# A change to a kernel

A Trainium2 kernel in raw Bass. Each change is traced through the code before it is run; then its result is given, and at the end why.

## The inputs

From the reference program:

~~~python
D_MODEL = 1024
BATCH = 1
SEQ = 256
DEPTH = 2
GRID_W = 64
CTX_LEN = 256
HEAD_DIM = 64
N_HEADS_A = 8
N_KV_A = 2
N_HEADS_B = 8
N_HEADS_C = 8
N_KV_C = 2
MIX_WIDTH = HEAD_DIM * (N_HEADS_A + N_HEADS_B + N_HEADS_C)
Q_BLOCK = 128
NB_ROWS = 8
NB_COLS = 16
WINDOW = 128
ROPE_THETA = 10000.0
EPS = 1e-6
IN_SIZES = (
    N_HEADS_A * HEAD_DIM, N_KV_A * HEAD_DIM, N_KV_A * HEAD_DIM,
    N_HEADS_B * HEAD_DIM, N_HEADS_B * HEAD_DIM, N_HEADS_B * HEAD_DIM,
    N_HEADS_C * HEAD_DIM, N_KV_C * HEAD_DIM, N_KV_C * HEAD_DIM,
    MIX_WIDTH,
)
IN_WIDTH = sum(IN_SIZES)
NSA_HEADS = 8
NSA_KV_GROUPS = 2
NSA_REP = NSA_HEADS // NSA_KV_GROUPS
CMP_LEN = 32
CMP_STRIDE = 16
CMP_HIDDEN = 128
SEL_BLOCK = 64
SEL_TOPK = 16
WINDOW_2 = 512
MOBA_HEADS = 8
MOBA_BLOCK = 256
MOBA_TOPK = 3
D_FF = 2816
NEG = -1e30
TINY = 1e-30
FORCE_BONUS = 1e4
NSA_WIDTH = NSA_HEADS * HEAD_DIM
NSA_KV_WIDTH = NSA_KV_GROUPS * HEAD_DIM
MOBA_WIDTH = MOBA_HEADS * HEAD_DIM
def setup_inputs(seed=0):
    out = dict(first_inputs(seed))
    for name, value in second_inputs(seed + 1).items():
        if name != "x":
            out[name + "_2"] = value
    return out
def setup_inputs(seed=0):
    import zlib
    import numpy as np
    out = dict(_drawn_inputs(seed))
    spreads = {}
    factors = {'q_norm_a': 8.0,
     'k_norm_a': 8.0,
     'rpb_b': 8.0,
     'sink_c': 8.0,
     'ffn1_norm_2': 8.0,
     'mix_norm_2': 8.0,
     'cmpk_pos_2': 8.0,
     'cmpv_pos_2': 12.953,
     'ffn2_norm_2': 8.0,
     'final_norm_2': 31.999}
    for name, (base, spread) in spreads.items():
        noise = np.random.default_rng([zlib.crc32(name.encode()), seed]).standard_normal(out[name].shape)
        drawn = base * np.exp(spread * noise) if base else spread * noise
        out[name] = __import__('jax').numpy.asarray(drawn.astype(out[name].dtype))
    for name, factor in factors.items():
        out[name] = (out[name] * factor).astype(out[name].dtype)
    return out
~~~

## The kernel

This version passes the check below. Parts that the changes do not touch are left out, as marked.

~~~python
from contextlib import ExitStack
from dataclasses import asdict, dataclass
import numpy as np
import concourse.bass as bass
from concourse import mybir
F32 = mybir.dt.float32
F32R = mybir.dt.float32r
ACT = mybir.ActivationFunctionType
ALU = mybir.AluOpType
AX = mybir.AxisListType
P = 128
D = 1024
# ... lines 13 to 65 left out
def block1_stages(l):
    ctx = l == 0
    nq = 4 if ctx else 2
# ... lines 69 to 76 left out
    def turn(m):
        return Stage("turn" + m, l, turns=0 if m == "B" else nq + 2)
# ... lines 79 to 84 left out
            qkv("A"), gate("A"), turn("A"), attn("A"),
            qkv("B"), wout("A"), gate("B"), turn("B"), attn("B"),
            qkv("C"), wout("B"), gate("C"), turn("C"), attn("C"), wout("C")]
def block2_stages():
    down = Stage("down1", 0, panels=DOWN_PANELS, steps=4, ticks=DOWN_PANELS + 3)
    return [Stage("up1", 0, panels=FT, steps=FT, ticks=FT), down,
            Stage("norm2", 0, norms=1, xtiles=8),
            Stage("cmp_kv", 0, panels=1, steps=1, ticks=1, turns=2),
            Stage("nsa_g", 0, panels=1, steps=1, ticks=1), Stage("nsa_q", 0, panels=2, steps=1, ticks=2, tiles=1),
            Stage("nsa_kv", 0, panels=4, steps=4, ticks=4, tiles=1),
            Stage("moba_qkv", 0, panels=6, steps=3, ticks=6, tiles=3),
            Stage("turn_nsa", 0, turns=4), Stage("cmp_attn", 0, cmps=1),
            Stage("turn_moba", 0, turns=4),
            Stage("attn", 0, panels=2 * D // PW, ticks=2 * D // PW, units=24, groups=12, pairs=8),
            Stage("merge", 0, panels=D // PW, steps=D // PW, ticks=D // PW, merges=4),
            Stage("out", 0, panels=4, steps=4, ticks=4),
            Stage("norm3", 0, norms=1, xtiles=8), Stage("up2", 0, panels=FT, steps=FT, ticks=FT),
            Stage("down2", 0, panels=DOWN_PANELS, steps=4, ticks=DOWN_PANELS + 3),
            Stage("next_norm", 0, norms=1, xtiles=8)]
def plan():
    one = {}
    at = dict.fromkeys(COUNTED, 0)
    for l in range(LAYERS):
        for s in block1_stages(l):
            s.at = dict(at)
            one[s.name, l] = s
            uses = asdict(s)
            for c in COUNTED:
                at[c] += uses[c]
    at["norms"] += 1
    two = {}
    start = dict(at)
    for s in block2_stages():
        s.at = dict(at)
        two[s.name] = s
        uses = asdict(s)
        for c in COUNTED:
            at[c] += uses[c]
    per_layer = {c: at[c] - start[c] for c in COUNTED}
    return one, two, start, per_layer
ONE, TWO, START2, PER_LAYER = plan()
def tick_tables():
    of_panel, of_step = {}, {}
    for s in [*ONE.values(), *TWO.values()]:
        p, q, t = s.at["panels"], s.at["steps"], s.at["ticks"]
        if s.name.startswith("down"):
            ends = sorted({*DOWN_STEP_ENDS, *((i + 1) * NB for i in range(DOWN_PANELS))})
            for i in range(DOWN_PANELS):
                of_panel[p + i] = t + ends.index((i + 1) * NB) + 1
            for i, e in enumerate(DOWN_STEP_ENDS):
                of_step[q + i] = t + ends.index(e) + 1
            assert len(ends) == s.ticks
            continue
        for i in range(s.panels):
            of_panel[p + i] = t + (i + 1) * s.ticks // s.panels
        for i in range(s.steps):
            of_step[q + i] = t + -(-(i + 1) * s.ticks // s.steps)
    return of_panel, of_step
PANEL_TICK, STEP_TICK = tick_tables()
ADA_SET = {s.at["panels"] + r for s in ONE.values() if s.name.startswith(("ada", "attn")) for r in range(s.panels)}
NSA_G = TWO["nsa_g"].at["panels"]
PLAIN = {NSA_G, TWO["nsa_kv"].at["panels"] + 1, TWO["nsa_kv"].at["panels"] + 3}
UNSPLIT = ADA_SET | PLAIN
def split_index(n):
    return n - sum(a < n for a in UNSPLIT)
def raw_index(n):
    return n - sum(a < n for a in PLAIN)
RAWS = [n for n in range(START2["panels"], START2["panels"] + PER_LAYER["panels"]) if n not in PLAIN]
SPLITS = [n for n in range(START2["panels"] + PER_LAYER["panels"] + 4) if n not in UNSPLIT]
def qkv_places(mixer, j):
    if mixer == "B":
        return [((Q1, K1, V1)[j // 2], (j % 2) * PW, 0, PW)]
    return [(Q1, j * PW, 0, PW)] if j < 2 else [(K1, 0, 0, P), (V1, 0, P, P)]
def bcast(ap, axis, n):
    dims = [list(d) for d in ap.ap]
    return bass.AP(ap.tensor, ap.offset, dims[:axis] + [[0, n]] + dims[axis:])
ROPED2 = 2 * LAYERS
def turn_slots(m, nq):
    if m == "B":
        slots = [[], [], [], []]
# ... lines 165 to 172 stand in the diff
ENTRY = LAYERS
RESTS = 3
DVE_START2, DVE_LAYER = 191, 77
POOL_ENTRY = 7
PANELS = START2["panels"] + LAYERS * PER_LAYER["panels"]
SPARE = 2
assert START2["panels"] % 2 == 0 and PER_LAYER["panels"] % 2 == 0
assert START2["steps"] % 2 == 0 and PER_LAYER["steps"] % 2 == 0
CONST = {}
_at = 0
for _name, _n in (("ones", P), ("sel", 2), ("eps", 1), ("ident", P),
                  ("cos1", TT * HD), ("sin1", TT * HALF), ("nsin1", TT * HALF),
                  ("cos2", TT * HALF), ("sin2", TT * HALF), ("nsin2", TT * HALF),
                  ("cosc", HALF), ("sinc", HALF), ("nsinc", HALF),
                  ("cmp_add", TT * NCMP), ("cmp_keep", TT * NCMP), ("head_of", NH), ("fold", 32), ("mask", 448), ("window", 5 * P)):
    CONST[_name] = (_at, _at + _n)
    _at += _n
NCONST = _at
NKEPT, NMASK = CONST["mask"][0], CONST["mask"][1] - CONST["mask"][0]
BIASES = 2 * 512
NFIRST = CONST["eps"][1]
SMALL1 = {"norm_w": (0, 8), "ada_b": (8, 32), "qn": (32, 96), "kn": (96, 160), "sink": (160, 168)}
NSMALL1 = 168
SMALL2 = {"n1": (0, 8), "n2": (8, 16), "n3": (16, 24), "pos": (24, 56), "w2k": (56, 120), "w2v": (120, 184),
          "n1_next": (184, 192)}
NSMALL2 = 192
NSMALLG = 16 + 2 * KT
Q1, K1, V1 = 0, 2048, 4096
Q2, KC2, KS2, VS2, M2 = 0, 1024, 1536, 2048, 2560
PT0 = 0
def program(nc, ctx, xin, smallg, small1, small2, consts, rpb, weights, out):
    def sb(name, cols, dt=F32):
        return ctx.enter_context(nc.sbuf_tensor(name, [P, cols], dt))
    def sem(name):
        return ctx.enter_context(nc.semaphore(name))
    raw = sb("raw_panels", 2 * PAN)
    whi = sb("panels_hi", 2 * PAN, F32R)
    wlo = sb("panels_lo", 2 * PAN, F32R)
    xT = sb("xT", KT * 2 * T)
    NACT = 2048 + FT * T
    acts = sb("acts", 2 * NACT, F32R)
    ahi, alo = acts[:, 0:NACT], acts[:, NACT:2 * NACT]
    tok = sb("token_major", 3 * 2048)
    work = sb("work", 2560)
    qT = sb("qT_split", 2 * 2048, F32R)
    kT = sb("kT_split", 2 * 2048, F32R)
    gates = sb("gates", 2048)
    bias = sb("near_bias", BIASES + 5 * P)
    cst = sb("consts_sb", NKEPT)
    sm1 = sb("small1_sb", LAYERS * NSMALL1)
    sm2all = sb("small2_layers", LAYERS * NSMALL2)
    sm2 = sb("small2_sb", NSMALL2)
    smg = sb("smallg_sb", NSMALLG)
    mod = sb("modulation", LAYERS * 48)
    moda = sb("modulation_scale", LAYERS * 16)
    rs = sb("token_scale", T)
    rcol = sb("token_scale_columns", 2)
    warm = sb("table_scratch", 1)
    stats = sb("softmax_stats", 8 * 8)
    maskr = sb("masks_rounded", NMASK, F32R)
    hstat = sb("head_stats", 40)
    gT = sb("branch_gates", 48)
    cmpw = sb("cmp_work", 256)
    csil = sb("silu_c", KT * 32)
    cstat = sb("cmp_stats", 16)
    pcT = gates[:, 1280:1280 + T]
    vblk = gates[:, 1536:1536 + 4 * P]
    kcp = sb("cmp_keys", 2 * 4 * NCMP, F32R)
    glu = sb("cmp_hidden", 32 + P)
    kct = sb("cmp_keys_tok", 2 * P)
    psum = ctx.enter_context(nc.psum_tensor("bank", [P, 8 * 512], F32))
    banks = [psum[:, i * 512:(i + 1) * 512] for i in range(8)]
    def const(name, rows=slice(0, P)):
        a, b = CONST[name]
        return cst[rows, a:b]
    ident, ones, eps = const("ident"), const("ones"), const("eps")
    loaded = [sem(f"panel_loaded{i}") for i in range(2)]
    hi_ready, lo_ready = sem("panel_hi_ready"), sem("panel_lo_ready")
    tick, tile_done = sem("pe_panel_or_step_done"), sem("token_tile_projected")
    freed = sem("projection_banks_freed")
# ... lines 253 to 694 left out
    def _(act):
# ... lines 696 to 707 left out
        def round_panel(n):
            round_half(n, 0)
            round_half(n, 1)
# ... lines 711 to 721 left out
        def modulate_first(k, n):
# ... lines 723 to 738 left out
            round_panel(n + 1)
# ... lines 740 to 782 left out
        def attention(blk, mixer, with_ctx, st):
            steps, pairs = attention_plan(blk, mixer, with_ctx)
            g0, p0 = st.at["groups"], st.at["pairs"]
            late = late_gate(mixer, st.layer) if blk == 1 else 0
# ... lines 787 to 845 left out
        for l in range(LAYERS):
            wctx = l == 0
            nq = 4 if wctx else 2
# ... lines 849 to 859 left out
            for m in MIX1:
                def qkv(m):
                    st = ONE["qkv" + m, l]
                    s, tiles = st.at["steps"] - 1, st.at["tiles"]
                    for j in range(st.panels):
                        n = st.at["panels"] + j
                        if j in pairs_of(m):
                            round_panel(n + 2)
                            continue
                        s += 1
                        if j - 1 in pairs_of(m):
# ... lines 871 to 873 left out
                            if m == "B" and j < 4:
# ... lines 875 to 882 left out
                                round_panel(n + 2)
# ... lines 884 to 891 left out
                            round_panel(n + 2)
# ... lines 893 to 896 left out
                        if m == "A" and j < 2:
                            round_panel(n + 2)
# ... lines 899 to 912 left out
                        if m == "C":
                            round_panel(n + 2)
# ... lines 915 to 926 left out
                def wout(m):
                    st = ONE["wout" + m, l]
                    for q in range(4):
# ... lines 930 to 948 left out
                        if q % 2:
                            n = st.at["panels"] + q // 2 + 2
                            round_panel(n)
# ... lines 952 to 956 left out
                def gate(m):
                    st = ONE["gate" + m, l]
                    b = ONE["turn" + m, l].at["turns"]
                    slots = turn_slots(m, nq)
                    for j in range(2):
                        n, s = st.at["panels"] + j, st.at["steps"] + j
                        for kind, tt in slots[2 * j] + slots[2 * j + 1] * j:
# ... lines 964 to 967 left out
                        for c in range(1 if j and late_gate(m, l) else 2):
# ... lines 969 to 971 left out
                        for kind, tt in slots[1] if j == 0 else ():
                            turns_hi(b, *((q_turned(0, tt), HD ** -0.5) if kind == "q" else (k_turned(0, m, tt),)))
                            b += 1
                        if j == 0:
                            round_panel(n + 2)
# ... lines 977 to 988 left out
        for layer in range(LAYERS):
# ... lines 990 to 1040 left out
            q0, kv0, m0 = (TWO[x].at["panels"] for x in ("nsa_q", "nsa_kv", "moba_qkv"))
            round_panel(q0)
# ... lines 1043 to 1052 left out
            act.activation(gate_rows, step_banks(s)[0], ACT.Copy).then_inc(freed, 1)
            round_panel(q0 + 1)
            def tokens(name, c):
                st = TWO[name]
                s, n = st.at["steps"] + c, st.at["panels"] + 2 * c + (2 if name == "nsa_kv" else 1)
                if name == "nsa_kv":
                    act.wait_ge(freed, now(freed, s + 2))
                else:
                    act.wait_ge(freed, now(freed, s))
                for tt in range(TT):
                    act.wait_ge(*((tick, now(tick, PANEL_TICK[n])) if tt else (tile_done, now(tile_done, st.at["tiles"] + c + 1))))
                    bank, scale = step_banks(s)[tt], rcol[:, tt:tt + 1]
                    if name == "nsa_q":
                        e = act.activation(tok[:, Q2 + tt * 512:Q2 + (tt + 1) * 512], bank[:, :], ACT.Identity, scale=scale)
                    elif name == "nsa_kv":
                        dst = tok[:, KS2:KS2 + 1024].rearrange("p (c t w) -> p c t w", c=2, t=2)[:, :, tt, :]
                        e = act.activation(dst.rearrange("p c (j w) -> p c j w", j=2),
                                           bank[:, :].rearrange("p (j c w) -> p c j w", j=2, c=2), ACT.Identity, scale=scale)
                    else:
                        a = M2 + tt * 1536 + c * 512
                        e = act.activation(tok[:, a:a + 512], bank[:, :], ACT.Identity, scale=scale)
                e.then_inc(freed, 1)
            def compress_out(j):
                s = TWO["nsa_kv"].at["steps"] + 2 * j + 1
                begin(s)
                act.activation(compress_rows(j), step_banks(s)[0][:, 0:P], ACT.Copy).then_inc(freed, 1)
            def compress_gelu(j):
                act.wait_ge(folded, now(folded, j + 2))
                dst, src = glu[:, 0:32], step_banks(TWO["nsa_kv"].at["steps"] + 2 * j + 1)[1][:, 0:32]
                if j == 1:
                    dst = glu[:, 32:32 + P].rearrange("p (g r c) -> p g r c", g=2, r=4)
                    src = bcast(src.rearrange("p (g c) -> p g c", g=2), 2, 4)
                act.activation(dst, src, ACT.Gelu_apprx_tanh).then_inc(fold_out, 1)
            round_panel(kv0)
            b = st.at["turns"]
            x2 = gates[:, 0:4 * 272].rearrange("p (k t) -> p k t", k=4)
            for tt in range(TT):
                src = tile4(turn_bank(b)[:, :], 4)
                o = 1 - tt
                turns(b, (x2[0:HD, :, tt * P:(tt + 1) * P], src[0:HD]),
                      (x2[HD:P, :, tt * P - tt:tt * P + P - 1], src[HD:P, :, o:P]))
                b += 1
            act.wait_ge(folded, now(folded, 1))
            for tt in range(TT):
                e = act.activation(gT[:, tt * 24:(tt + 1) * 24], step_banks(TWO["nsa_g"].at["steps"])[1][:, tt * 24:(tt + 1) * 24],
                                   ACT.Sigmoid, scale=rcol[:, tt:tt + 1])
            e.then_inc(fold_out, 1)
            tokens("nsa_q", 0)
            round_panel(kv0 + 2)
            begin(TWO["nsa_kv"].at["steps"])
            act.sem_inc(freed, 1)
            compress_out(0)
            round_panel(m0)
            tokens("nsa_kv", 0)
            compress_out(1)
            compress_gelu(0)
            b = TWO["turn_nsa"].at["turns"]
            round_panel(m0 + 1)
            act.wait_ge(cm_pe, now(cm_pe, 1))
            act.activation(kct[0:32, 0:HD], banks[7][0:32, 0:HD], ACT.Copy).then_inc(cm_act, 1)
            compress_gelu(1)
            round_panel(m0 + 2)
            for tt in range(TT):
                turns_hi(b, q_turned(0, tt), HD ** -0.5)
                b += 1
            tokens("moba_qkv", 0)
            round_panel(m0 + 3)
            for tt in range(TT):
                turns_hi(b, k_turned(0, "nsa", tt))
                b += 1
            act.wait_ge(cm_pe, now(cm_pe, 2))
            act.activation(cmp_keys_part(0, 0), cmp_keys_from(0), ACT.Copy)
            act.activation(cmp_keys_part(0, 1), cmp_keys_from(1), ACT.Copy).then_inc(cm_act, 1)
            round_panel(m0 + 4)
            tokens("moba_qkv", 1)
            round_panel(m0 + 5)
            act.wait_ge(cm_dve, now(cm_dve, 3))
            act.activation(cmpw[:, :], cmpw[:, :], ACT.Exp).then_inc(cm_act, 1)
            b = TWO["turn_moba"].at["turns"]
            for tt in range(TT):
# ... lines 1133 to 1141 stand in the diff
            st = TWO["merge"]
            for j in range(4):
                act.wait_ge(merge_scaled, now(merge_scaled, 2 * j + 2))
                for c in range(2):
                    g = merge_gate_place(2 * j + c)
                    act.activation(g, g, ACT.Sigmoid).then_inc(merge_gate, 1)
                round_half(st.at["panels"] + j + 2, 0)
                act.wait_ge(merged, now(merged, st.at["merges"] + j + 1))
                act.activation(ahi[:, H2 + 2048 + j * 512:H2 + 2048 + (j + 1) * 512],
                               work[:, (j % 2) * 1024 + 512:(j % 2) * 1024 + 1024], ACT.Copy).then_inc(mhi_ready, 1)
                round_half(st.at["panels"] + j + 2, 1)
            st = TWO["out"]
            for j in range(4):
                if j < RESTS:
                    residual_rest(st.at["steps"] + j, 1.0)
                round_half(st.at["panels"] + j + 2, 0)
                act.wait_ge(freed, now(freed, st.at["steps"] + j + 1))
                norm_hi(small("n3"), (2 * j, 2 * j + 1))
                round_half(st.at["panels"] + j + 2, 1)
            norm_root(TWO["norm3"].at["norms"])
            up(TWO["up2"], FT)
            down(TWO["down2"], small("n1_next"))
            k = TWO["next_norm"].at["norms"]
            if layer < LAYERS - 1:
                norm_root(k)
            else:
                act.wait_ge(suma_done, now(suma_done, k))
                root(cstat[:, 8:12], banks[7][:, 0:4])
            Place.layer = None
    @block.vector
    def _(dve):
        chain = Chain(dve_chain)
        Place.layer = Place.turn = None
        def split_half(n, h):
            if n in UNSPLIT:
                return
            dve.wait_ge(hi_ready, now(hi_ready, 2 * split_index(n) + h + 1))
            a, b = h * PAN // 2, (h + 1) * PAN // 2
            dve.tensor_tensor(slot_lo(n, a, b), raw_of(n, a, b),
                              slot_hi(n, a, b).bitcast(F32), ALU.subtract).then_inc(lo_ready, 1)
        def split_panel(n):
            split_half(n, 0)
            split_half(n, 1)
        def begin(s):
            dve.wait_ge(tick, now(tick, STEP_TICK[s]))
            dve.wait_ge(freed, now(freed, s))
        def inverse(dst, k):
            dve.wait_ge(std_ready, now(std_ready, k))
            return dve.reciprocal(dst, dst)
        def second_norm(k):
            st = ONE["wout" + MIX1[-1], 0]
            n = st.at["panels"] + 3
            def normed(kt):
                half = x_normed(kt)[:, 0:T]
                dve.tensor_tensor(half, half, banks[7][:, 0:T], ALU.mult).then_inc(tile_ready, 1)
            def latents_lo(kt):
                dve.wait_ge(xhi_ready, 8 * k + kt + 1)
                i = 48 + kt * 2
                dve.scalar_tensor_tensor(act_x(alo, 1, kt, 0, T), x_normed(kt)[:, 0:T], mod[:, i:i + 1],
                                         act_x(ahi, 1, kt, 0, T).bitcast(F32), ALU.add, ALU.subtract).then_inc(x_split, 1)
            scaled_c(2, 0, 3)
            scaled_c(3, 0, 4)
            inverse(cstat[:, 0:4], 3).then_inc(inv_cols, 1)
            dve.wait_ge(xl_ready, KT)
            dve.wait_ge(scale_rows, 1)
            normed(0)
            normed(1)
            latents_lo(0)
            normed(2)
            latents_lo(1)
            begin(st.at["steps"] + 3)
            residual_c(3, 1).then_inc(freed, 1)
            latents_lo(2)
            normed(4)
            latents_lo(3)
            normed(6)
            latents_lo(4)
            scaled_c(2, 1, st.at["steps"] + 3)
            scaled_c(3, 1, st.at["steps"] + 4)
            inverse(cstat[:, 4:8], 4).then_inc(inv_cols, 1)
# ... lines 1222 to 1308 left out
        def attention(blk, mixer, with_ctx, st):
            steps, pairs = attention_plan(blk, mixer, with_ctx)
            g0, p0 = st.at["groups"], st.at["pairs"]
            late = late_gate(mixer, st.layer) if blk == 1 else 0
# ... lines 1313 to 1316 left out
            for i in range(len(steps) + 6):
                j = i - 4
                if 0 <= j < len(steps) and steps[j].last:
# ... lines 1320 to 1327 left out
                    elif blk == 1:
# ... lines 1329 to 1469 left out
        for l in range(LAYERS):
# ... lines 1471 to 1488 left out
            def head_norm(j, split=None):
# ... lines 1490 to 1492 left out
                if split is not None and not wctx:
                    split_half(split, 0)
# ... lines 1495 to 1500 left out
                if split is not None:
                    split_half(split, 0 if wctx else 1)
# ... lines 1503 to 1511 left out
                if split is not None and wctx:
                    split_half(split, 1)
# ... lines 1514 to 1535 left out
            def rotate(j):
                if j == 2:
                    rope_tiles(K1, 0, 2, dup=True)
                elif j is not None:
# ... lines 1540 to 1583 left out
            def gate(m):
                b = ONE["turn" + m, l].at["turns"]
                slots = turn_slots(m, nt)
                for j in range(2):
                    for kind, tt in slots[2 * j] + slots[2 * j + 1]:
# ... lines 1589 to 1594 left out
                    if j == 0 and late_gate(m, l):
                        split_panel(n)
                    if j == 1 and not late_gate(m, l):
# ... lines 1598 to 1658 left out
        for layer in range(LAYERS):
# ... lines 1660 to 1725 left out
            def rotate(tt, what):
# ... lines 1727 to 1730 left out
                elif what == "nsa_k":
# ... lines 1732 to 1737 left out
            q0, kv0, m0 = (TWO[x].at["panels"] for x in ("nsa_q", "nsa_kv", "moba_qkv"))
# ... lines 1739 to 1761 left out
            split_panel(m0)
# ... lines 1763 to 1766 left out
            split_panel(m0 + 1)
# ... lines 1768 to 1771 left out
            split_panel(m0 + 2)
            for tt in range(TT):
                turns_lo(b + tt, b + tt - 2, q_turned(0, tt), q_turned(1, tt), HD ** -0.5)
            split_panel(m0 + 3)
# ... lines 1776 to 1784 left out
            split_panel(m0 + 4)
# ... lines 1786 to 1794 left out
            split_panel(m0 + 5)
# ... lines 1796 to 1820 left out
            split_panel(m0 + 6)
# ... lines 1822 to 1866 left out
    def _(pe):
# ... lines 1868 to 1896 left out
        def feature_major_rest(n, bank, m, rhs, inputs=None, blocks=range(NB)):
# ... lines 1898 to 1954 left out
        def warming(n, bank=banks[5], source=work[:, 2048:2560]):
# ... lines 1956 to 1969 left out
        def token_sums(bank, squares, ready, steps, done=None):
# ... lines 1971 to 1999 left out
        def attention(blk, mixer, with_ctx, st, ahead):
            steps, pairs = attention_plan(blk, mixer, with_ctx)
            g0, p0 = st.at["groups"], st.at["pairs"]
            late = late_gate(mixer, st.layer) if blk == 1 else 0
# ... lines 2004 to 2096 left out
        for l in range(LAYERS):
# ... lines 2098 to 2120 left out
                            warming(2 if j == 2 else 3, banks[2])
                        ada_panel(j, banks[5 + j % 2])
                    if t:
                        pe.wait_ge(pair_ready, t)
                    for j in (2 * t, 2 * t + 1):
                        pe.wait_ge(freed, st.at["steps"] + j + 1)
                        r, c = ROWS0 + (j % 2) * PW, 4 * (t + 4 * (j % 2))
                        o = to_columns(tok[:, r:r + PW], banks[4][:, c:c + 4])
                    o.then_inc(pair_cols, 1)
                    if t:
                        first_products(2 * t - 2)
                        first_products(2 * t - 1)
                first_products(KT - 2)
                first_products(KT - 1).then_inc(tick, 1)
            else:
                over_rows_of_tokens(banks[5], 0)
                warming(2, banks[4], squares_a(0))
            def qkv(m):
                st = ONE["qkv" + m, l]
                s = st.at["steps"] - 1
                for j in range(st.panels):
                    n = st.at["panels"] + j
                    if j in pairs_of(m):
                        tiles = token_tiles(m, j, wctx)
                        pair = [step_banks(s + 1 + tt // 2)[tt % 2] for tt in range(tiles)]
                        near = near_tiles(j, wctx)[1:3] if m == "B" and j < 4 else None
                        token_half(n, 0, pair, 1, s + 1, done=(0, 1) if j == 0 else (), near=near)
                        token_half(n + 1, 1, pair, 1, s + 1, near=near)
                        s += tiles // 2
                        continue
                    if j - 1 in pairs_of(m):
                        continue
                    s += 1
                    if m == "A" and j == 0 and wctx:
                        continue
                    take(s)
                    full = qkv_places(m, j)[0][0] != Q1 or wctx
                    dst = [step_banks(s)[tt // 2][:, (tt % 2) * PW:(tt % 2 + 1) * PW] for tt in range(4 if full else 2)]
                    if m == "A" and j == 0:
                        for kt in range(KT):
                            if kt == 3:
                                token_sums(banks[4], squares_b, (accb_ready, sqb_ready), (0, 3), sumb_done)
                            if kt == 5:
                                pe.wait_ge(inva_ready, 1)
                                over_rows_of_tokens(banks[5], 1)
                            need(n, kt // 4)
                            pe.wait_ge(x_split, 8 * k + kt + 1)
                            wh, wl = wblock(n, kt)
                            for tt, d in enumerate(dst):
                                xh, xl = (act_x(x, 1, kt, tt * P, (tt + 1) * P) for x in (ahi, alo))
                                o = mm3(d, xh, xl, wh, wl, kt == 0 and tt % 2 == 0, kt == KT - 1)
                    else:
                        for tt, d in enumerate(dst):
                            if m == "A" and j == 2 and tt == 2 and not wctx:
                                pe.wait_ge(ctx_split, KT)
                            o = token_major(n, d, 1, tt)
                    o.then_inc(tick, 1)
            def qkv_ahead(m, k):
                st = ONE["qkv" + m, l]
                s = st.at["steps"]
                tiles = {0: (0,), 1: (1,)}.get(k, ()) if m == "B" or not wctx else {1: (0, 1)}.get(k, ())
                for tt in tiles:
                    if tt == 0:
                        take(s)
                    if m == "B":
                        feature_quarter(st.at["panels"], 0, 0, step_banks(s)[tt], tt, *near_tiles(0, wctx)[1:3])
                        continue
                    token_quarter(st.at["panels"], 0, 0, step_banks(s)[tt], tt, 1)
            def turn_tile(m, kind, tt, b):
                if kind == "q":
                    a = Q1 + tt * 512
                    turn(b, [tok[:, a + i * P:a + (i + 1) * P] for i in range(4)])
                else:
                    turn(b, [work[:, 1024 + t * 256 + g * P:1024 + t * 256 + (g + 1) * P]
                             for g in range(2) for t in (2 * tt, 2 * tt + 1)])
            def gate(m):
                st = ONE["gate" + m, l]
                b = ONE["turn" + m, l].at["turns"]
                slots = turn_slots(m, nt)
                for j in range(2):
# ... lines 2201 to 2211 stand in the diff
                            pe.wait_ge(consts_in, 32)
                        if slots[2 * j + c] and b == ONE["turn" + m, l].at["turns"]:
                            if m != "B":
                                pe.wait_ge(q_roped, 2 * l + (1 if m == "A" else 2))
                            pe.wait_ge(freed, now(freed, ONE["qkv" + m, l].at["steps"] + ONE["qkv" + m, l].steps))
                            if ONE["attn" + m, l].at["pairs"] >= 1:
                                pe.wait_ge(omul, now(omul, ONE["attn" + m, l].at["pairs"]))
                        for kind, tt in slots[2 * j + c]:
                            if kind == "k" and m != "B":
                                pe.wait_ge(roped, 2 * l + (1 if m == "A" else 2))
                            turn_tile(m, kind, tt, b)
                            b += 1
                        if split:
                            feature_major(n, step_banks(s)[c][:, 0:w], c,
                                          lambda b: (act_x(ahi, 1, b, 0, w), act_x(alo, 1, b, 0, w)),
                                          range(4, NB), begins=False).then_inc(tick, 1)
            def wout_product(m, j, c, e, kt):
                st = ONE["wout" + m, l]
                n, s = st.at["panels"] + j, st.at["steps"] + 2 * j + c
                a = kt * 512 + (2 * c + e) * P
                need(n, (a + P - 1) // (PAN // 2))
                ux = [x[:, U1 + kt * 512:U1 + kt * 512 + w] for x in (ahi, alo)]
                return mm3(step_banks(s)[e][:, 0:w], slot_hi(n, a, a + P), slot_lo(n, a, a + P), *ux, kt == 0, kt == 3)
            def wout_tile(kt, halves, done=()):
                st, at = ONE["woutC", l], ONE["attnC", l]
                for c in halves:
                    if c in done:
                        continue
                    if kt == 0:
                        take(st.at["steps"] + c)
                    pe.wait_ge(usplit, at.at["pairs"] + (NPAIR if wctx else 0) + kt + 1)
                    for e in range(2):
                        o = wout_product("C", 0, c, e, kt)
                    if kt == 3:
                        o.then_inc(tick, 1)
            def wout_ahead(k):
                if k == 0 and not wctx:
                    wout_tile(0, (0,))
                if k == 1 and not wctx:
                    wout_tile(1, (0,))
                    wout_tile(0, (1,))
                    wout_tile(1, (1,))
                if k == 1 and wctx:
                    wout_tile(0, (0, 1))
            def wout(m):
                st = ONE["wout" + m, l]
                at = ONE["attn" + m, l]
                if m != "C":
                    pe.wait_ge(usplit, at.at["pairs"] + at.pairs)
                if m == "C":
                    for kt in range(4):
                        wout_tile(kt, range(2), () if kt > 1 or kt and wctx else range(2))
                for j in range(2):
                    n = st.at["panels"] + j
                    for c in range(2):
                        if m == "C" and j == 0:
                            continue
                        s = st.at["steps"] + 2 * j + c
                        take(s)
                        if m == "C" and wctx and j + c == 2:
                            pe.wait_ge(mod_ready, 2)
                            for part in range(2):
                                for e in range(2):
                                    for kt in range(4):
                                        a = kt * 512 + (2 + e) * P
                                        need(n, (a + P - 1) // (PAN // 2))
                                        ux = [x[:, U1 + kt * 512 + part * T:U1 + kt * 512 + (part + 1) * T] for x in (ahi, alo)]
                                        o = mm3(step_banks(s)[part][:, e * T:(e + 1) * T], slot_hi(n, a, a + P), slot_lo(n, a, a + P),
                                                *ux, kt == 0 and e == 0, kt == 3)
                                        if (part, e, kt) == (0, 1, 0):
                                            token_sums(banks[6], squares_a, (acca_ready, sqa_ready), (0,))
                                        if (part, e, kt) == (1, 0, 1):
                                            token_sums(banks[6], squares_a, (acca_ready, sqa_ready), (2,))
                                        if (part, e, kt) == (1, 0, 3):
                                            token_sums(banks[6], squares_a, (acca_ready, sqa_ready), (3,), suma_done)
                                        if (part, e, kt) == (1, 1, 2):
                                            over_rows_of_tokens(banks[7], 0)
                                if part == 0:
                                    o.then_inc(last_latents, 1)
                            o.then_inc(tick, 1)
# ... lines 2292 to 2522 left out
def weight_stream(a):
# ... lines 2524 to 2537 left out
    for l in range(LAYERS):
        w_in, w_out = a["w_in"][l], a["w_out"][l]
        gate0 = w_in.shape[1] - 3 * hb
        def qkv(m):
            for j in range(QKV_PANELS[m]):
# ... lines 2543 to 2545 left out
                elif j - 1 not in pairs_of(m):
# ... lines 2547 to 2686 left out
    both = np.concatenate([a["x"][0].T.reshape(KT, P, T), a["ctx"][0].T.reshape(KT, P, T)], 2)
# ... lines 2688 to 2698 left out
~~~

## The check

Each version is built for the chip and then run in the instruction-level simulator with its race detector on. The run must end, and the outputs must be finite and agree with the reference within bounds. A version can fail by a data race, a semaphore race, a deadlock, NaN or inf, wrong values, a read of memory that it has not written, or a refusal by the build. The simulator fills memory that was never written with NaN and refuses most reads of bytes that still belong to an earlier tile. The race detector takes semaphore waits and drains, with what follows from them, as order. Queue order serves between TensorE's matmuls and transposes, except in the row-tile case below; on another engine it does not order a compute instruction's write after an earlier compute instruction's read, whatever the distance. It also counts as data races, when nothing orders them, two engines on one PSUM bank and 32-partition quadrant, reads included; two matmuls from different row tiles of one tiling mode into one bank and quadrant; and two Pool instructions in which different Q7 cores both read or both write the same 16 partitions, the cores being counted from each operand's start partition. A wait on an engine's compute instruction covers its earlier compute instructions. Most reads of SBUF or PSUM bytes last written under another tensor's name are refused, padding included.

## Change 1, to the kernel above

~~~diff
--- before.py
+++ after.py
@@ -165,8 +165,10 @@
     elif m == "C":
         slots = [[("q", 2), ("q", 3)], [("k", 0), ("k", 1)], [("q", 0), ("q", 1)], []]
         slots = slots if nq == 4 else [slots[2], slots[1], [], []]
+    elif nq == 4:
+        slots = [[], [("q", 0), ("q", 1)], [("k", 0), ("k", 1), ("q", 2), ("q", 3)], []]
     else:
-        slots = [[], [("q", 0), ("q", 1)], [("k", 0), ("k", 1), ("q", 2), ("q", 3)], []]
+        slots = [[], [("q", 0), ("q", 1)], [], [("k", 0), ("k", 1)]]
     return [[x for x in slot if x[0] == "k" or x[1] < nq] for slot in slots]
 def late_gate(m, l):
     return 0 if (m, l) == ("A", 1) else 3 * l + "ABC".index(m) + 1 - l
@@ -1133,9 +1135,9 @@
                 turns_hi(b + tt, q_turned(0, TT + tt), HD ** -0.5)
             round_panel(m0 + 6)
             tokens("moba_qkv", 2)
-            round_panel(m0 + 7)
             act.wait_ge(cm_pe, now(cm_pe, 5))
             act.activation(pcT, banks[7][:, 0:T], ACT.Copy).then_inc(cm_act, 1)
+            round_panel(m0 + 7)
             for tt in range(TT):
                 turns_hi(b + TT + tt, k_turned(0, "moba", tt))
             attention(2, None, False, TWO["attn"])
@@ -2201,11 +2203,11 @@
                     n, s = st.at["panels"] + j, st.at["steps"] + j
                     take(s)
                     for c in range(1 if j and late_gate(m, l) else 2):
-                        split = j == 1 and wctx
+                        split = j == 1 and (wctx or m == "A" and c == 1)
                         o = feature_major(n, step_banks(s)[c][:, 0:w], c,
                                           lambda b: (act_x(ahi, 1, b, 0, w), act_x(alo, 1, b, 0, w)),
                                           range(4 if split else NB), ends=not split)
-                        if c == 1 or j and late_gate(m, l) and not split:
+                        if not split and (c == 1 or j and late_gate(m, l)):
                             o.then_inc(tick, 1)
                         if m == "A" and wctx and j + c == 0:
                             pe.wait_ge(pads_zero, 1)
~~~

### Trace

1. The diff, hunk by hunk.
 - `turn_slots`: mixer A with nq = 2 moves k0, k1 from slot 2 to slot 3. nq = 4 keeps its list. This touches the turn order b, the turn banks, `work[:, 1024:]` and `kT`.
 - ACT, block 2: `round_panel(m0 + 7)` moves below the wait for cm_pe 5 and the `pcT` copy from banks[7].
 - PE `gate`: `split` becomes true also for m = "A", j = 1, c = 1. The tick condition becomes `not split and (...)`. This touches `step_banks(s)[1]` and tick.

2. Slot lists for A, layer 1. Before: [], [q0,q1], [k0,k1], []. After: [], [q0,q1], [], [k0,k1]. Is slot 3 ever visited by PE? `late_gate("A", 1)` returns 0, so `range(2)` runs at j = 1 and 2*j+c reaches 3. All four tiles are issued, matching `turns` = nq + 2 = 4.

3. Do ACT and DVE visit the same b? ACT at j = 0 takes slots[0] + slots[1]*0, then slots[1] as q0, q1 (b0, b1). At j = 1 it takes slots[2] + slots[3]*1, k0, k1 (b2, b3). DVE concatenates slots[2*j] + slots[2*j+1]: q0, q1, then k0, k1. PE issues q at slot 1 and k at slot 3. All three numberings are the same as before.

4. Could another case change? Layer 0 A has nq = 4 and keeps k0, k1, q2, q3 in slot 2, where `range(1)` still reaches it because late_gate is 1. B has empty slots. C has its own branch.

5. Ticks, layer 1 A. j0c0: split false, c = 0, j = 0, none. j0c1: one. j1c0: split false, late gate 0, none. j1c1: split true, so none at the first half and one from the `range(4, NB)` half. That is two ticks for two panels, as before. Layer 0: j0c1 one; j1c0 split, one after the second half. Layer 1 B and C: j1c0 is not split and late_gate is nonzero (4 and 5), one. No count moves.

6. Accumulation across the turns: the first call on `step_banks(s)[1]` runs blocks 0–3 with `ends=False`, then k0, k1 go to turn banks, then blocks 4–7 with `begins=False`. Could a transpose clear the open group? The Trainium skill states that a first matmul clears bits over its whole bank and quadrants, so a shared bank would matter. `turn_bank` is left out. In the old code `take(s)` preceded the k turns and c = 1 wrote `step_banks(s)[1]` right after them, with no further take at that point. A turn bank equal to that bank would have been overwritten with ACT and DVE still evacuating it. The banks are therefore distinct. `step_banks(s)[0]` and `[1]` are separate operands evacuated after the same tick.

7. Does PE now need something that comes only after the k turns? Its c = 0 product already ran all blocks of panel n, so both halves, hi and lo, were awaited there. c = 1 reads the same panel, and `take(s)` covers the step. The k turns still wait `roped` at 2*1+1 = 3. DVE produces it without the gate's second tick in the old order, where that tick also came after the turns. ACT takes k turns before its gate activations at j = 1, while PE issues k turns before the tick. No cycle appears.

8. The first-turn guard, `b == ...at["turns"]`, fires at slot 1 for q0 in both versions, so its freed and omul waits remain ahead of every turn. `work[:, 1024:]` is read somewhat later, but still ahead of the same tick, and its turn completion still signals.

9. ACT move. Which waits no longer stand before the `pcT` copy? The rounding can wait for the load of m0+7 and release of slot m0+5. `tokens("moba_qkv", 2)` uses n = m0 + 4 + 1 = m0+5 and at tt = 1 waits `PANEL_TICK[n]`, so release of m0+5 is already known. The copy reads banks[7] after cm_pe 5 and writes gates 1280–1535, clear of x2 at 0–1087.

10. Does cm_pe 5 depend on panel m0+7? moba_qkv holds m0 to m0+5, so m0+7 is the second attn panel. Stages put cmp_attn and turn_moba before attn. DVE's printed splits reach m0+6; the m0+7 split and the fifth cm_pe lie in omitted lines. Nothing printed puts that split ahead of what cm_pe 5 needs. hi_ready keeps its panel order.

11. Weighing: no printed fault. The riskiest access is the open group in `step_banks(s)[1]` across k turns, closed by the bank argument of step 6 and the `begins=False` half carrying the tick. The residual risk is a cycle through omitted DVE lines around m0+7. The forecast is a pass.

Verdict before the run: it passes the check (chance of passing: 84 in 100).

### Result

The version passed the check. It also gave the right result on a Trainium2 chip.

## Why change 1 passed

A near version failed with a data race:

~~~text
PsumBankConflict: PSUM bank conflict (core 0): Activation READ(bank) and the earlier PE WRITE(bank) both use PSUM bank 1, partitions 0-31, and nothing orders them: the earlier instruction is PE instruction #2854 and engine Activation is only synchronized with PE instructions through #2842.
Prior Instruction I-10454 :  PE Matmult out=[dt.float32@bank_set+512:[[4096, 128], [1, 256]]] in=[dt.float32r@acts_set+3584:[[15360, 128], [1, 256]], dt.float32r@panels_lo_set+1920:[[4096, 128], [1, 128]]] start_tensor_calc=False stop_tensor_calc=True tile_size=(128, 128) tile_position=(0, 0)  update:S[pe_panel_or_step_done]++1
[cut]
~~~

From that version to this one:

~~~diff
--- before.py
+++ after.py
@@ -2208,5 +2208,5 @@
                                           lambda b: (act_x(ahi, 1, b, 0, w), act_x(alo, 1, b, 0, w)),
                                           range(4 if split else NB), ends=not split)
-                        if c == 1 or j and late_gate(m, l) and not split:
+                        if not split and (c == 1 or j and late_gate(m, l)):
                             o.then_inc(tick, 1)
                         if m == "A" and wctx and j + c == 0:
~~~

The place most easily broken is the layer 1 gate of mixer A. There `late_gate` is 0 and `wctx` is false, so at j = 1, c = 1 the new `split` is true. The product into `step_banks(s)[1]` is then issued in two parts: blocks 0–3 with `ends=not split`, then the k turns, then `range(4, NB)` with `begins=False` and its own `.then_inc(tick, 1)`. The bank is complete only at that increment. The line `if not split and (c == 1 or j and late_gate(m, l)):` suppresses the increment after the first part, so this gate adds two ticks for two panels.

The near version had `c == 1 or j and late_gate(m, l) and not split`. Python's `and` binds first, so c == 1 ticked despite `split`. The half-finished product raised `tick` one early. The message fits: the PE write to bank 1 has `stop_tensor_calc=True`, 256 columns and the update `pe_panel_or_step_done`, so it is the last matmul of a finished product. The Activation read was ordered only through #2842, twelve instructions before #2854, which would be the whole second part if `mm3` issues three matmuls per block (its body is left out). That the pair is this gate is likely; the message does not name the stage.

The rule that a cross-engine read of a bank needs order after the write comes from the message and the Trainium skill's PSUM page.

The trace in hindsight. The forecast was right. Step 5 decided it: for layer 1 A it counts one tick at j = 0, none at j = 1, c = 0, and one from the `range(4, NB)` half, which recounts to two. Step 11 ranks the open group across the k turns above the tick condition that broke the near version, yet names the second half carrying the tick. Step 6 infers distinct banks from the old order because `turn_bank` is left out; step 7 rests on the unseen body of `feature_major`, and step 10 on omitted DVE lines. The pass settles in the simulator the doubts about a shared turn bank and a cycle around `round_panel(m0 + 7)`; the correct chip run agrees.

To carry over. When a product is split into two issues around other work, count the completion increments for every layer, mixer and c, reading the `and`/`or` precedence literally. No part before the last may bring the semaphore to the count for which the engine that reads the bank waits.
